# A change to a kernel

A Trainium2 kernel in Tile for eight cores. Each change is traced through the code before it is run; then its result is given, and at the end why.

## The inputs

From the reference program:

~~~python
D_MODEL = 2048
BATCH = 1
SEQ = 256
DEPTH = 1
D_MIX = D_MODEL
D_FOX = D_MIX // 2
D_HGRN = D_MIX - D_FOX
FOX_HEADS = 8
FOX_HEAD_DIM = D_FOX // FOX_HEADS
HGRN_EXPAND = 128
HGRN_HEADS = D_HGRN // HGRN_EXPAND
HGRN_DV = D_HGRN // HGRN_HEADS
D_FF = 5632
CONV_WIDTH = 3
PLE_DIM = 256
Q_BLOCK = 128
CHUNK = 64
EPS = 1e-6
OFF_FOX_K = D_FOX
OFF_FOX_V = 2 * D_FOX
OFF_FOX_F = 3 * D_FOX
OFF_HG_Q = OFF_FOX_F + FOX_HEADS
OFF_HG_F = OFF_HG_Q + D_HGRN
OFF_HG_I = OFF_HG_F + D_HGRN
OFF_HG_G = OFF_HG_I + D_HGRN
N_IN = OFF_HG_G + D_HGRN
kernel_name = 'fox_hgrn2_parallel_hybrid_block'
_drawn_inputs = setup_float32
def setup_float32(seed: int = 0) -> dict:
    key = jax.random.key(0)
    ks = jax.random.split(key, 20)
    f32 = jnp.float32
    def nrm(k, shape, fan_in):
        return jax.random.normal(k, shape, f32) * fan_in ** -0.5
    def gain(k, shape):
        return 1.0 + 0.01 * jax.random.normal(k, shape, f32)
    return {
        'x': jax.random.normal(ks[0], (BATCH, SEQ, D_MODEL), f32),
        'p': jax.random.normal(ks[1], (DEPTH, BATCH, SEQ, PLE_DIM), f32),
        'g_mix_pre': gain(ks[2], (DEPTH, D_MODEL)),
        'w_in': nrm(ks[3], (DEPTH, D_MODEL, N_IN), D_MODEL),
        'b_fox_f': jax.random.uniform(ks[4], (DEPTH, FOX_HEADS), f32, minval=1.0, maxval=4.0),
        'w_hgrn_lb': 0.1 * jax.random.normal(ks[5], (DEPTH, D_HGRN), f32),
        'g_hgrn_out': gain(ks[6], (DEPTH, HGRN_DV)),
        'w_out': nrm(ks[7], (DEPTH, D_MIX, D_MODEL), D_MIX),
        'g_mix_post': gain(ks[8], (DEPTH, D_MODEL)),
        'g_ffn_pre': gain(ks[9], (DEPTH, D_MODEL)),
        'w_up': nrm(ks[10], (DEPTH, D_MODEL, 2 * D_FF), D_MODEL),
        'conv_w': nrm(ks[11], (DEPTH, CONV_WIDTH, 2 * D_FF), CONV_WIDTH),
        'conv_b': 0.01 * jax.random.normal(ks[12], (DEPTH, 2 * D_FF), f32),
        'w_down': nrm(ks[13], (DEPTH, D_FF, D_MODEL), D_FF),
        'g_ffn_post': gain(ks[14], (DEPTH, D_MODEL)),
        'g_ple_in': gain(ks[15], (DEPTH, D_MODEL)),
        'w_ple_gate': nrm(ks[16], (DEPTH, D_MODEL, D_MODEL), D_MODEL),
        'w_ple_proj': nrm(ks[17], (DEPTH, PLE_DIM, D_MODEL), PLE_DIM),
        'g_ple_post': gain(ks[18], (DEPTH, D_MODEL)),
    }
def setup_float32(seed=0):
    import zlib
    import numpy as np
    out = dict(_drawn_inputs(seed))
    spreads = {}
    factors = {'g_mix_pre': 3.495,
     'g_hgrn_out': 34.377,
     'g_mix_post': 35.768,
     'g_ffn_pre': 40.4,
     'conv_b': 41.867,
     'g_ffn_post': 184.293,
     'g_ple_in': 175.018,
     'g_ple_post': 200.0}
    for name, (base, spread) in spreads.items():
        noise = np.random.default_rng([zlib.crc32(name.encode()), seed]).standard_normal(out[name].shape)
        drawn = base * np.exp(spread * noise) if base else spread * noise
        out[name] = __import__('jax').numpy.asarray(drawn.astype(out[name].dtype))
    for name, factor in factors.items():
        out[name] = (out[name] * factor).astype(out[name].dtype)
    return out
def setup_inputs():
    return {k: jnp.asarray(v).astype(jnp.bfloat16) for k, v in setup_float32(0).items()}
~~~

## The kernel

This version passes the check below.

~~~python
import numpy as np
import concourse.bass as bass
from concourse import mybir
ACTF = mybir.ActivationFunctionType
ALU = mybir.AluOpType
AX = mybir.AxisListType
BF = mybir.dt.bfloat16
HF = mybir.dt.float16
F32 = mybir.dt.float32
EPS = 1e-6
D = 2048
G8 = [list(range(8))]
HS = (64, 32, 16, 8, 4, 2, 1)
def input_shard_spec():
    a = ("core_a", "core_b", "hbm")
    return {
        "w_out": (None, None, a),
        "w_down": (None, a, None),
        "w_ple_gate": (None, None, a),
        "w_ple_proj": (None, None, a),
        "g_mix_post": (None, a),
        "g_ffn_pre": (None, a),
        "g_ffn_post": (None, a),
        "g_ple_in": (None, a),
        "g_ple_post": (None, a),
    }
def _constants():
    t = np.arange(128)
    s = t[:, None]
    cols = [s > t]
    for h in HS:
        mid = t - t % (2 * h) + h - 1
        lower = (t % (2 * h)) < h
        cols.append(np.where(lower, (s > t) & (s <= mid), (s > mid) & (s <= t)))
    cols.append(s <= t)
    cols.append(s < t)
    s32, t32 = np.arange(128)[:, None] % 32, np.arange(32)[None, :]
    for h in HS[2:]:
        same = (s32 // (2 * h)) == (t32 // (2 * h))
        cols.append(same & (s32 % (2 * h) < h) & (t32 % (2 * h) >= h))
    cols.append(s32 == t32)
    return np.concatenate(cols, axis=1).astype(np.uint8)
def kernel(tc, ins, outs):
    nc = tc.nc
    pid = nc.sync.partition_id()
    E = mybir.EngineType
    with (
        tc.sbuf_pool(name="sb", bufs=1) as sb,
        tc.sbuf_pool(name="wk", bufs=2) as wk,
        tc.psum_pool(name="ps", bufs=1) as pp,
        tc.manual_schedule(engines={E.PE, E.Activation, E.DVE, E.Pool, E.SP}),
    ):
        _body(tc, nc, ins, outs, pid, sb, wk, pp)
def _body(tc, nc, ins, outs, pid, sb, wk, pp):
    act, vec, pool, pe, sp = nc.scalar, nc.vector, nc.gpsimd, nc.tensor, nc.sync
    share = {"fs00": "w_hf", "fs01": "w_hf2", "fs10": "w_hq", "fs11": "w_hq2", "fr00": "w_q", "fr01": "w_q2",
             "fr10": "w_k", "fr11": "w_k2", "HP0": "Yh", "HP1": "w_if", "OT0": "w_o", "OT1": "hT0", "w_mx": "hT1",
             "w_g": "x", "aT0": "EB", "aT1": "EK", "eh": "w_hg", "ja0": "EB", "jv0": "EK", "ja1": "EQ", "jv1": "prod"}
    def S(name, shape, dt=BF):
        return sb.tile(shape, dt, name=name, tag=share.get(name, name))
    def W(name, shape, dt=BF):
        return wk.tile(shape, dt, name=name)
    def P(bank, name, shape, dt=F32):
        return pp.tile(shape, dt, name=name, tag=f"b{bank}")
    def mm(out, lhsT, rhs, start, stop):
        return pe.matmul(out, lhsT, rhs, start=start, stop=stop, skip_group_check=True)
    def after(inst, other):
        tc.add_manual_dep(inst.ins, other.ins.name,
                          mybir.DependencyInfo(mybir.DependencyClass.Sync, mybir.DependencyReason.DATA),
                          reason="placed by hand")
    epst = S("epst", [128, 1], F32)
    vec.memset(epst[:], EPS)
    def rsqrt(out, ssum, n):
        act.activation(out, ssum, ACTF.Ln, scale=1.0 / n, bias=epst[:])
        act.activation(out, out, ACTF.Exp, scale=-0.5)
    x = S("x", [128, 2, D])
    xsrc = ins["x"][0].rearrange("(a p) f -> p a f", p=128)
    act.dma_start(out=x[:, 0, :], in_=xsrc[:, 0, :])
    act.dma_start(out=x[:, 1, :], in_=xsrc[:, 1, :])
    act.preload_act_table_set("natural_log_exp_and_others")
    gv = S("gv", [21, 128])
    sp.dma_start(out=gv[0:16, :], in_=ins["g_mix_pre"][0].rearrange("(k f) -> k f", f=128))
    const = nc.inline_tensor(_constants(), name="mix_consts")
    cu8 = S("cu8", list(const.shape), mybir.dt.uint8)
    win = ins["w_in"][0].rearrange("(kt p) n -> p kt n", p=128)
    def load_in(name, off):
        t = [S(name, [128, 8, 128]), S(name + "2", [128, 8, 128])]
        for c in range(2):
            sp.dma_start(out=t[c][:], in_=win[:, 8 * c : 8 * c + 8, bass.ds(pid * 128 + off, 128)])
        return [t[k // 8][:, k % 8, :] for k in range(16)]
    w_hf = load_in("w_hf", 4104)
    sp.dma_start(out=cu8[:], in_=const[:, :])
    for i, n in enumerate(("g_ffn_pre", "g_ple_in")):
        sp.dma_start(out=gv[16 + 2 * i : 18 + 2 * i, :], in_=ins[n][0].rearrange("(k f) -> k f", f=128))
    sp.dma_start(out=gv[20:21, :], in_=ins["g_hgrn_out"][0:1, :])
    w_hq = load_in("w_hq", 3080)
    w_if = S("w_if", [128, 16, 129])
    sp.dma_start(out=w_if[:, :, 0:128], in_=win[:, :, bass.ds(pid * 128 + 5128, 128)])
    sp.dma_start(out=w_if[:, :, 128:129], in_=win[:, :, bass.ds(pid + 3072, 1)])
    bfox = S("bfox", [128, 1])
    sp.dma_start(out=bfox[:], in_=ins["b_fox_f"][0:1, bass.ds(pid, 1)].to_broadcast([128, 1]))
    w_q = load_in("w_q", 0)
    w_k = load_in("w_k", 1024)
    w_hg = load_in("w_hg", 6152)
    w_v = load_in("w_v", 2048)
    w_o = S("w_o", [128, 16, 256])
    sp.dma_start(out=w_o[:], in_=ins["w_out"][0].rearrange("(kt p) n -> p kt n", p=128))
    ident = S("ident", [128, 128])
    pool.memset(ident[:], 1.0)
    pool.affine_select(ident[:], ident[:], pattern=[[1, 128]], base=0, channel_multiplier=-1,
                       compare_op=ALU.is_equal, fill=0.0)
    identh = S("identh", [128, 128], HF)
    pool.tensor_copy(identh[:], ident[:])
    c_one = S("c_one", [128, 128])
    pool.memset(c_one[:], 1.0)
    onef = S("onef", [128, 128], F32)
    pool.memset(onef[:], 1.0)
    AT = S("AT", [128, 2, 128], HF)
    pool.memset(AT[:], 0.0)
    Yh = S("Yh", [128, 8, 256], HF)
    Yf = S("Yf", [128, 8, 256], HF)
    STm = [S(f"STm{b}", [128, 8, 3], F32) for b in range(2)]
    H = [S(f"H{b}", [128, 8, 256], HF) for b in range(2)]
    fs = [[S(f"fs{b}{p}", [128, 8, 128]) for p in range(2)] for b in range(2)]
    def gather(cc, sem, dst, src):
        inc = cc.remote_dma_broadcast_einops(dst, src, remote_sem=sem, repeat="R p f -> S p R f")
        cc.wait_inc(sem, inc, acquire=[dst])
    with tc.collective(replica_groups=G8, shared_outs=[Yh[:], Yf[:], STm[0][:], STm[1][:], H[0][:], H[1][:]],
                       sems=6) as cc:
        ss = S("ss", [128, 2, 2], F32)
        s0 = S("s0", [128, 2], F32)
        rx = S("rx", [128, 2], F32)
        pg = P(6, "pg", [128, 16], BF)
        pe.transpose(pg[:], gv[0:16, :], ident[0:16, 0:16])
        gT = S("gT", [128, 16], F32)
        for a in range(2):
            ja = S(f"ja{a}", [128, 1024])
            jv = S(f"jv{a}", [128, 1024])
            act.activation(ja[:], x[:, a, 0:1024], ACTF.Square, accum_out=ss[:, a, 0:1])
            vec.scalar_tensor_tensor(jv[:], x[:, a, 1024:2048], 1.0, x[:, a, 1024:2048], ALU.mult, ALU.mult,
                                     accum_out=ss[:, a, 1:2])
            if a == 0:
                vec.tensor_copy(gT[:], pg[:])
        hT0 = S("hT0", [128, 8, 256], HF)
        hT1 = S("hT1", [128, 8, 256], HF)
        hT = [(hT0, hT1)[k // 8][:, k % 8, :] for k in range(16)]
        ptx = [P(g, f"ptx{g}", [128, 4, 256], BF) for g in range(4)]
        for a in range(2):
            for kt in range(16):
                pe.transpose(ptx[kt // 4][:, kt % 4, 128 * a : 128 * a + 128], x[:, a, 128 * kt : 128 * kt + 128], ident[:])
        def evac(g):
            t = (hT0, hT1)[g // 2]
            k0 = 4 * (g % 2)
            if g % 2 == 0:
                vec.tensor_tensor(t[:, k0 : k0 + 4, :], ptx[g][:],
                                  gT[:, 4 * g : 4 * g + 4].unsqueeze(2).to_broadcast([128, 4, 256]), ALU.mult)
            else:
                for k in range(4):
                    act.activation(t[:, k0 + k, :], ptx[g][:, k, :], ACTF.Copy, scale=gT[:, 4 * g + k : 4 * g + k + 1])
        evac(0)
        evac(1)
        vec.tensor_tensor(s0[:], ss[:, :, 0], ss[:, :, 1], ALU.add)
        evac(2)
        evac(3)
        rsqrt(rx[:], s0[:], D)
        diag = S("diag", [128, 2, 128], F32)
        for a in range(2):
            pool.tensor_scalar(diag[:, a, :], ident[:], rx[:, a : a + 1], None, ALU.mult)
        cst = S("cst", [128, 1152])
        pool.tensor_copy(cst[:], cu8[:, 0:1152])
        c_seg = cst[:, 0:1024]
        c_pre = cst[:, 1024:1152]
        c_msk = S("c_msk", [128, 192])
        pool.tensor_copy(c_msk[:], cu8[:, 1280:1472])
        c_cau = S("c_cau", [128, 128])
        pool.tensor_scalar(c_cau[:], cu8[:, 1152:1280], -1e30, None, ALU.mult)
        bfx = S("bfx", [128, 1], F32)
        pool.tensor_copy(bfx[:], bfox[:])
        def tokmajor(bank, name, w, n):
            ps = P(bank, name, [128, 2, n])
            for kt in range(16):
                for b in range(2):
                    mm(ps[:, b, :], hT[kt][:, 128 * b : 128 * b + 128], w[kt], b == 0 and kt == 0, kt == 15)
            return ps
        def featmajor(bank, name, w):
            ps = P(bank, name, [128, 256])
            for kt in range(16):
                mm(ps[:], w[kt], hT[kt], kt == 0, kt == 15)
            return ps
        pz = tokmajor(4, "pz_hf", w_hf, 128)
        prB = P(6, "prB", [128, 2, 128])
        for a in range(2):
            mm(prB[:, a, :], onef[:], diag[:, a, :], True, True)
        rB = S("rB", [128, 256], F32)
        zt = S("zt", [128, 2, 128], F32)
        ab = S("ab", [128, 2, 128], F32)
        zm = S("zm", [128, 2, 128], F32)
        lf = S("lf", [128, 2, 128], HF)
        kk = S("kk", [128, 2, 128], HF)
        for b in range(2):
            vec.tensor_scalar(zt[:, b], pz[:, b], rx[:, b : b + 1], None, ALU.mult)
        act.activation(ab[:], zt[:], ACTF.Abs)
        act.activation(ab[:], ab[:], ACTF.Exp, scale=-1.0)
        act.activation(ab[:], ab[:], ACTF.Ln, bias=1.0)
        vec.tensor_scalar(zm[:], zt[:], 0.0, -1.0, ALU.max, ALU.mult)
        vec.tensor_copy(rB[:], prB[:].rearrange("p a t -> p (a t)"))
        vec.scalar_tensor_tensor(lf[:], zt[:], 0.0, ab[:], ALU.min, ALU.subtract)
        vec.tensor_tensor(zm[:], zm[:], ab[:], ALU.subtract)
        act.activation(kk[:], zm[:], ACTF.Exp)
        ps_hq = featmajor(7, "ps_hq", w_hq)
        qT = S("qT", [128, 2, 128], HF)
        vec.tensor_tensor(qT[:].rearrange("p b t -> p (b t)"), ps_hq[:], rB[:], ALU.mult)
        EB = S("EB", [128, 2, 8, 128], HF)
        for b in range(2):
            for c in range(2):
                pD = P(2 * b + c, f"pD{b}{c}", [128, 512])
                if b == 1 and c == 0:
                    mm(pD[:, 0:128], lf[:, b, :], c_pre, True, True)
                    mm(pD[:, 128:512], lf[:, b, :], c_seg[:, 128:512], True, True)
                else:
                    mm(pD[:], lf[:, b, :], c_seg[:, 512 * c : 512 * c + 512], True, True)
                act.activation(EB[:, b, 4 * c : 4 * c + 4, :].rearrange("p l t -> p (l t)"), pD[:], ACTF.Exp)
        pkT = P(4, "pkT", [128, 2, 128], HF)
        for b in range(2):
            pe.transpose(pkT[:, b, :], kk[:, b, :], identh[:])
        kT = S("kT", [128, 2, 128], HF)
        vec.tensor_copy(kT[:], pkT[:])
        EK = S("EK", [128, 2, 8, 128], HF)
        EQ = S("EQ", [128, 2, 8, 128], HF)
        for b in range(2):
            for c in range(2):
                for dst, src, skip in ((EK, kT, 1), (EQ, qT, 0)):
                    l0 = 1 if c == 0 and b == skip else 4 * c
                    l1 = 4 * c + 4
                    vec.tensor_tensor(dst[:, b, l0:l1, :], EB[:, b, l0:l1, :],
                                      src[:, b, :].unsqueeze(1).to_broadcast([128, l1 - l0, 128]), ALU.mult)
        pz_if = tokmajor(5, "pz_if", [w_if[:, k, :] for k in range(16)], 129)
        iv = S("iv", [128, 2, 128], HF)
        zf = S("zf", [128, 2], F32)
        fa = S("fa", [128, 2], F32)
        lff = S("lff", [128, 2], HF)
        for b in range(2):
            act.activation(iv[:, b], pz_if[:, b, 0:128], ACTF.Copy, scale=rx[:, b : b + 1])
        for b in range(2):
            vec.tensor_scalar(zf[:, b : b + 1], pz_if[:, b, 128:129], rx[:, b : b + 1], bfx[:], ALU.mult, ALU.add)
        act.activation(fa[:], zf[:], ACTF.Abs)
        act.activation(fa[:], fa[:], ACTF.Exp, scale=-1.0)
        act.activation(fa[:], fa[:], ACTF.Ln, bias=1.0)
        vec.tensor_scalar(zf[:], zf[:], 0.0, -1.0, ALU.min, ALU.mult)
        vec.tensor_tensor(lff[:], zf[:], fa[:], ALU.add)
        ps_q = featmajor(6, "ps_q", w_q)
        fq = S("fq", [128, 256], HF)
        vec.scalar_tensor_tensor(fq[:], ps_q[:], float(128 ** -0.5), rB[:], ALU.mult, ALU.mult)
        pAd = P(1, "pAd", [128, 2, 6, 32])
        for b in range(2):
            for g in range(4):
                sl = slice(32 * g, 32 * g + 32)
                mm(pAd[sl, b, 5, :], kT[:, b, sl], qT[:, b, sl], True, True)
                for l in range(5):
                    mm(pAd[sl, b, l, :], EK[:, b, 3 + l, sl], EQ[:, b, 3 + l, sl], True, True)
        pA = P(0, "pA", [128, 3, 128])
        for b in range(2):
            mm(pA[0:64, 1 + b, 64:128], EK[:, b, 1, 0:64], EQ[:, b, 1, 64:128], True, True)
            mm(pA[0:32, 1 + b, 32:64], EK[:, b, 2, 0:32], EQ[:, b, 2, 32:64], True, True)
            mm(pA[64:96, 1 + b, 96:128], EK[:, b, 2, 64:96], EQ[:, b, 2, 96:128], True, True)
        mm(pA[:, 0, :], EK[:, 0, 0, :], EQ[:, 1, 0, :], True, True)
        prod = S("prod", [128, 2, 192], F32)
        red = S("red", [128, 2, 32], F32)
        vec.tensor_tensor(prod[:], pAd[:].rearrange("p b l t -> p b (l t)"),
                          c_msk[:].unsqueeze(1).to_broadcast([128, 2, 192]), ALU.mult)
        vec.tensor_reduce(red[:], prod[:].rearrange("p b (l t) -> p b t l", l=6), AX.X, ALU.add)
        A01 = S("A01", [128, 128], HF)
        act.copy(AT[0:64, :, 64:128], pA[0:64, 1:3, 64:128])
        act.copy(AT[0:32, :, 32:64], pA[0:32, 1:3, 32:64])
        act.copy(AT[64:96, :, 96:128], pA[64:96, 1:3, 96:128])
        act.copy(A01[:], pA[:, 0, :])
        for g in range(4):
            sl = slice(32 * g, 32 * g + 32)
            (pool.tensor_copy if g == 0 else act.copy if g == 1 else vec.tensor_copy)(
                AT[sl, :, 32 * g : 32 * g + 32], red[sl, :, :])
        pS = P(3, "pS", [128, 384])
        bc = lambda b: lff[:, b : b + 1].to_broadcast([128, 128])
        mm(pS[:, 0:128], bc(0), c_pre, True, False)
        mm(pS[:, 128:256], bc(0), c_pre, False, False)
        mm(pS[:, 256:384], bc(0), c_one[:], False, False)
        mm(pS[:, 256:384], bc(1), c_pre, False, False)
        mm(pS[:, 0:128], ident[:], c_cau[:], False, False)
        mm(pS[:, 256:384], ident[:], c_cau[:], False, False)
        ps_k = featmajor(2, "ps_k", w_k)
        fk = S("fk", [128, 256], HF)
        vec.tensor_tensor(fk[:], ps_k[:], rB[:], ALU.mult)
        pO = P(0, "pO", [128, 2, 128])
        mm(pO[:, 0, :], iv[:, 0, :], AT[:, 0, :], True, True)
        mm(pO[:, 1, :], iv[:, 0, :], A01[:], False, False)
        mm(pO[:, 1, :], iv[:, 1, :], AT[:, 1, :], False, True)
        mm(pS[:, 0:128], fq[:, 0:128], fk[:, 0:128], False, True)
        mm(pS[:, 128:384], fq[:, 128:256], fk[:], False, True)
        osq = S("osq", [128, 256])
        pO_ = pO[:].rearrange("p b t -> p (b t)")
        act.activation(osq[:], pO_, ACTF.Square)
        pR = P(1, "pR", [128, 256])
        mm(pR[:], c_one[:], osq[:], True, True)
        nmx = S("nmx", [128, 2], F32)
        sm = S("sm", [128, 2], F32)
        Pr = S("Pr", [128, 384], HF)
        rng = (slice(0, 128), slice(128, 384))
        for b in range(2):
            vec.tensor_reduce(nmx[:, b : b + 1], pS[:, rng[b]], AX.X, ALU.max, negate=True)
        for b in range(2):
            act.activation(Pr[:, rng[b]], pS[:, rng[b]], ACTF.Exp, bias=nmx[:, b : b + 1], accum_out=sm[:, b : b + 1])
        vec.reciprocal(sm[:], sm[:])
        for b in range(2):
            vec.tensor_scalar(Pr[:, rng[b]], Pr[:, rng[b]], sm[:, b : b + 1], None, ALU.mult)
        ro = S("ro", [128, 256], F32)
        act.activation(ro[:], pR[:], ACTF.Ln, scale=1.0 / 128, bias=epst[:])
        pg2 = P(6, "pg2", [128, 21], BF)
        pe.transpose(pg2[:], gv[:], ident[0:21, 0:21])
        gT2 = S("gT2", [128, 5], F32)
        vec.tensor_copy(gT2[:], pg2[:, 16:21])
        ps_hg = featmajor(4, "ps_hg", w_hg)
        pPT = P(5, "pPT", [128, 3, 128], HF)
        for j in range(3):
            pe.transpose(pPT[:, j, :], Pr[:, 128 * j : 128 * j + 128], identh[:])
        PT = S("PT", [128, 3, 128], HF)
        gg = S("gg", [128, 256], F32)
        ge = S("ge", [128, 256], F32)
        vec.tensor_tensor(gg[:], ps_hg[:], rB[:], ALU.mult)
        act.activation(ge[:], gg[:], ACTF.Abs)
        act.activation(ge[:], ge[:], ACTF.Exp, scale=-1.0)
        act.activation(ge[:], ge[:], ACTF.Ln, bias=1.0)
        vec.tensor_copy(PT[:], pPT[:])
        gs = S("gs", [128, 256], F32)
        vec.scalar_tensor_tensor(gs[:], gg[:], gT2[:, 4:5], pO_, ALU.mult, ALU.mult)
        vec.scalar_tensor_tensor(ge[:], gg[:], 0.0, ge[:], ALU.min, ALU.subtract)
        vec.scalar_tensor_tensor(ro[:], ro[:], -0.5, ge[:], ALU.mult, ALU.add)
        act.activation(ro[:], ro[:], ACTF.Exp)
        yhg = S("yhg", [128, 256], HF)
        vec.tensor_tensor(yhg[:], gs[:], ro[:], ALU.mult)
        gather(cc, cc.sems[0], Yh[:], yhg[:])
        pz_v = tokmajor(7, "pz_v", w_v, 128)
        vv = S("vv", [128, 2, 128], HF)
        for b in range(2):
            act.activation(vv[:, b], pz_v[:, b], ACTF.Copy, scale=rx[:, b : b + 1])
        pY = P(2, "pY", [128, 2, 128])
        mm(pY[:, 0, :], vv[:, 0, :], PT[:, 0, :], True, True)
        mm(pY[:, 1, :], vv[:, 0, :], PT[:, 1, :], False, False)
        mm(pY[:, 1, :], vv[:, 1, :], PT[:, 2, :], False, True)
        yfx = S("yfx", [128, 256], HF)
        y_done = vec.tensor_copy(yfx[:], pY[:].rearrange("p b t -> p (b t)"))
        gather(cc, cc.sems[1], Yf[:], yfx[:])
        def load(gate, out, in_):
            d = sp.dma_start(out=out, in_=in_)
            after(d, gate)
        w_u = S("w_u", [128, 16, 2, 704])
        usrc = ins["w_up"][0].rearrange("(kt p) n -> p kt n", p=128)
        def load_u(gate, q0, q1):
            for q in range(q0, q1):
                k = 2 * (q // 2)
                load(gate, w_u[:, k : k + 2, q % 2, :], usrc[:, k : k + 2, bass.ds(pid * 704 + 5632 * (q % 2), 704)])
        xo = S("xo", [128, 2, 256])
        load(y_done, xo[:], xsrc[:, :, bass.ds(pid * 256, 256)])
        gp = {n: S(n, [128, 256]) for n in ("g_mix_post", "g_ffn_post", "g_ple_post")}
        load(y_done, gp["g_mix_post"][:], ins["g_mix_post"][0:1, :].to_broadcast([128, 256]))
        load_u(y_done, 0, 2)
        cwr = S("cwr", [8, 704])
        for half in range(2):
            cols = bass.ds(pid * 704 + 5632 * half, 704)
            load(y_done, cwr[3 * half : 3 * half + 3, :], ins["conv_w"][0][:, cols])
            load(y_done, cwr[6 + half : 7 + half, :], ins["conv_b"][0:1, cols])
        pt = S("pt", [128, 2, 256])
        load(y_done, pt[:], ins["p"][0, 0].rearrange("(a p) f -> p a f", p=128))
        w_pr = S("w_pr", [128, 2, 256])
        load(y_done, w_pr[:], ins["w_ple_proj"][0].rearrange("(k p) n -> p k n", p=128))
        load_u(y_done, 2, 4)
        def stats(b, name, src, gpost, res):
            st = S(f"st_{name}{b}", [128, 3], F32)
            mg = S(f"mg_{name}{b}", [128, 256], F32)
            j1, j2, j3 = (W(f"j{i}", [128, 256]) for i in range(3))
            m = vec.tensor_tensor(mg[:], src, gpost, ALU.mult)
            act.activation(j1[:], src, ACTF.Square, accum_out=st[:, 0:1])
            vec.scalar_tensor_tensor(j2[:], mg[:], 2.0, res, ALU.mult, ALU.mult, accum_out=st[:, 1:2])
            act.activation(j3[:], mg[:], ACTF.Square, accum_out=st[:, 2:3])
            return st, mg, m
        def post_rstd(b, name, ST):
            rd = S(f"rd_{name}{b}", [128, 3], F32)
            r = S(f"r_{name}{b}", [128, 2], F32)
            vec.tensor_reduce(rd[:], ST[:].rearrange("p r f -> p f r"), AX.X, ALU.add)
            rsqrt(r[:, 0:1], rd[:, 0:1], D)
            return rd, r
        def pre_rstd(b, name, rd, r, ssq):
            q = S(f"q_{name}{b}", [128, 1], F32)
            vec.scalar_tensor_tensor(q[:], rd[:, 2:3], r[:, 0:1], rd[:, 1:2], ALU.mult, ALU.add)
            vec.scalar_tensor_tensor(q[:], q[:], r[:, 0:1], ssq, ALU.mult, ALU.add)
            rsqrt(r[:, 1:2], q[:], D)
            return q
        def residual(b, name, mg, r, res, dt=F32):
            h = S(f"h_{name}{b}", [128, 256], dt)
            vec.scalar_tensor_tensor(h[:], mg[:], r[:, 0:1], res, ALU.mult, ALU.add)
            return h
        def featurize(b, name, t, gpre, bank, dt, idn):
            pT = P(bank, f"pT_{name}{b}", [128, 2, 128], dt)
            o = S(f"o_{name}{b}", [128, 2, 128], dt)
            for m in range(2):
                pe.transpose(pT[:, m, :], t[:, 128 * m : 128 * m + 128], idn[:])
            d = vec.tensor_tensor(o[:], pT[:], gpre.unsqueeze(2).to_broadcast([128, 2, 128]), ALU.mult)
            return o, d
        def project(b):
            pM = P(5 + b, f"pM{b}", [128, 256])
            for half, Y in ((1, Yh), (0, Yf)):
                for k in range(8):
                    mm(pM[:], Y[:, k, 128 * b : 128 * b + 128], w_o[:, 8 * half + k, :],
                       half == 1 and k == 0, half == 0 and k == 7)
            st, mg, m = stats(b, "m", pM[:], gp["g_mix_post"][:], xo[:, b, :])
            gather(cc, cc.sems[2 + b], STm[b][:], st[:])
            return mg, m
        def mix_norm(b, mg, rd, r):
            q = pre_rstd(b, "m", rd, r, s0[:, b : b + 1])
            h = residual(b, "m", mg, r, xo[:, b, :])
            hn = S(f"hn{b}", [128, 256], HF)
            vec.tensor_scalar(hn[:], h[:], r[:, 1:2], None, ALU.mult)
            o, d = featurize(b, "m", hn, gT2[:, 0:2], 5 + b, HF, identh)
            gather(cc, cc.sems[4 + b], H[b][:], o[:].rearrange("p m t -> p (m t)"))
            return h, q, d
        mg0, m0 = project(0)
        load_u(m0, 4, 8)
        rd0, r0 = post_rstd(0, "m", STm[0])
        mg1, m1 = project(1)
        h1, q1 = [None] * 2, [None] * 2
        h1[0], q1[0], d0 = mix_norm(0, mg0, rd0, r0)
        load_u(d0, 8, 16)
        pcw = P(0, "pcw", [128, 6, 8], BF)
        for j in range(5):
            pe.transpose(pcw[:, j, :], cwr[:, 128 * j : 128 * j + 128], ident[0:8, 0:8])
        pe.transpose(pcw[0:64, 5, :], cwr[:, 640:704], ident[0:8, 0:8])
        pe.transpose(pcw[64:128, 5, :], cwr[:, 640:704], ident[0:8, 0:8])
        rd1, r1 = post_rstd(1, "m", STm[1])
        cw = S("cw", [128, 11, 4], F32)
        cwp = cw[:, 0:10, :].rearrange("p (j two) f -> p two j f", two=2)
        h1[1], q1[1], d1 = mix_norm(1, mg1, rd1, r1)
        for half in range(2):
            vec.tensor_copy(cwp[:, half, :, 0:3], pcw[:, 0:5, 3 * half : 3 * half + 3])
            vec.tensor_copy(cwp[:, half, :, 3:4], pcw[:, 0:5, 6 + half : 7 + half])
            sl = slice(64 * half, 64 * half + 64)
            vec.tensor_copy(cw[sl, 10, 0:3], pcw[sl, 5, 3 * half : 3 * half + 3])
            vec.tensor_copy(cw[sl, 10, 3:4], pcw[sl, 5, 6 + half : 7 + half])
        w_d = S("w_d", [128, 6, D])
        dsrc = ins["w_down"][0]
        for j in range(6):
            n = 64 if j == 5 else 128
            load(d1, w_d[0:n, j, :], dsrc[128 * j : 128 * j + n, :])
        w_g = S("w_g", [128, 16, 256])
        gsrc = ins["w_ple_gate"][0].rearrange("(kt p) n -> p kt n", p=128)
        for q in range(2):
            load(d1, w_g[:, 8 * q : 8 * q + 8, :], gsrc[:, 8 * q : 8 * q + 8, :])
        for n in ("g_ffn_post", "g_ple_post"):
            load(d1, gp[n][:], ins[n][0:1, :].to_broadcast([128, 256]))
        w_mx = S("w_mx", [128, 16, 128])
        for q in range(8):
            for half in range(2):
                pool.tensor_copy(w_mx[:, 2 * q : 2 * q + 2, 64 * half : 64 * half + 64],
                                 w_u[:, 2 * q : 2 * q + 2, half, 640:704])
    hal = S("hal", [128, 11, 2], F32)
    hc = S("hc", [128, 11, 2], F32)
    hm = S("hm", [128, 11], F32)
    aT = [S(f"aT{b}", [128, 6, 128]) for b in range(2)]
    ubank = ((0, 1, 2), (3, 4, 7))
    NS = (4, 4, 3)
    pU = [[P(ubank[b][i], f"pU{b}{i}", [128, 4, 128]) for i in range(3)] for b in range(2)]
    def up_mm(b, slot, kt):
        w = w_mx[:, kt, :] if slot == 10 else w_u[:, kt, slot % 2, 128 * (slot // 2) : 128 * (slot // 2) + 128]
        mm(pU[b][slot // 4][:, slot % 4, :], w, H[b][:, kt // 2, 128 * (kt % 2) : 128 * (kt % 2) + 128],
           kt == 0 and slot % 4 == 0, kt == 15)
    def up(b, KO):
        for kt in range(KO):
            for slot in range(10):
                up_mm(b, slot, kt)
        for i in range(3):
            for kt in range(KO, 16):
                for slot in range(4 * i, min(4 * i + 4, 10)):
                    up_mm(b, slot, kt)
        for kt in range(16):
            up_mm(b, 10, kt)
    def conv(b, i):
        n = NS[i]
        if b == 0:
            vec.tensor_copy(hal[:, 4 * i : 4 * i + n, :], pU[0][i][:, 0:n, 126:128])
        for slot in range(4 * i, 4 * i + n):
            u = pU[b][i][:, slot % 4, :]
            cb = W(f"cb{slot % 2}", [128, 128], F32)
            act.activation(cb[:], u, ACTF.Identity, scale=cw[:, slot, 2:3], bias=cw[:, slot, 3:4])
            vec.scalar_tensor_tensor(cb[:, 1:128], u[:, 0:127], cw[:, slot, 1:2], cb[:, 1:128], ALU.mult, ALU.add)
            vec.scalar_tensor_tensor(cb[:, 2:128], u[:, 0:126], cw[:, slot, 0:1], cb[:, 2:128], ALU.mult, ALU.add)
            if b == 1:
                vec.tensor_tensor(cb[:, 0:2], cb[:, 0:2], hc[:, slot, :], ALU.add)
            if slot == 10:
                um = W("um", [64, 128], F32)
                vec.tensor_copy(um[:], cb[64:128, :])
                sg = W("sg", [128, 128], F32)
                act.activation(sg[0:64, :], cb[0:64, :], ACTF.Silu)
                pool.tensor_tensor(aT[b][0:64, 5, :], sg[0:64, :], um[:], ALU.mult)
            elif slot % 2 == 0:
                sg = W("sg", [128, 128], F32)
                act.activation(sg[:], cb[:], ACTF.Silu)
            else:
                pool.tensor_tensor(aT[b][:, slot // 2, :], sg[:], cb[:], ALU.mult)
    up(0, 12)
    ppT = P(5, "ppT", [128, 2, 256], BF)
    for k in range(2):
        for a in range(2):
            pe.transpose(ppT[:, k, 128 * a : 128 * a + 128], pt[:, a, 128 * k : 128 * k + 128], ident[:])
    pT = S("pT", [128, 2, 256])
    vec.tensor_copy(pT[:], ppT[:])
    act.preload_act_table_set("silu_and_others")
    for i in range(3):
        conv(0, i)
    pool.tensor_tensor(hc[:, :, 0], hal[:, :, 1], cw[:, :, 1], ALU.mult)
    pool.tensor_tensor(hm[:], hal[:, :, 0], cw[:, :, 0], ALU.mult)
    pool.tensor_tensor(hc[:, :, 0], hc[:, :, 0], hm[:], ALU.add)
    pool.tensor_tensor(hc[:, :, 1], hal[:, :, 1], cw[:, :, 0], ALU.mult)
    up(1, 12)
    pE = P(6, "pE", [128, 2, 256])
    for b in range(2):
        for k in range(2):
            mm(pE[:, b, :], pT[:, k, 128 * b : 128 * b + 128], w_pr[:, k, :], b == 0 and k == 0, b == 1 and k == 1)
    eh = S("eh", [128, 2, 256], F32)
    act.copy(eh[:], pE[:])
    fr = [[S(f"fr{b}{p}", [128, 8, 128]) for p in range(2)] for b in range(2)]
    STf = [S(f"STf{b}", [128, 8, 3], F32) for b in range(2)]
    HP = [S(f"HP{b}", [128, 8, 256]) for b in range(2)]
    STz = [S(f"STz{b}", [128, 8, 1], F32) for b in range(2)]
    OT = [S(f"OT{b}", [128, 8, 256]) for b in range(2)]
    dbank = ((0, 1, 2, 5), (3, 4, 7, 6))
    flat = [t[:] for u in (fr[0], fr[1], STf, HP, STz, OT) for t in u]
    with tc.collective(replica_groups=G8, shared_outs=flat, sems=12) as cc:
        def down(b, c):
            pd = P(dbank[b][c], f"pd{b}{c}", [128, 8, 64])
            for j in range(6):
                np_ = 64 if j == 5 else 128
                mm(pd[:].rearrange("p r f -> p (r f)"), aT[b][0:np_, j, :],
                   w_d[0:np_, j, :].rearrange("p (r q f) -> p q r f", r=8, q=4)[:, c], j == 0, j == 5)
            return pd
        def evacuate(b, c, pd):
            c2 = 64 * (c % 2)
            (act.copy if c % 2 else vec.tensor_copy)(fs[b][c // 2][:, :, c2 : c2 + 64], pd[:])
            if c % 2:
                p = c // 2
                sem = cc.sems[2 * b + p]
                inc = cc.remote_dma_broadcast_einops(fr[b][p][:], fs[b][p][:], remote_sem=sem,
                                                     rearrange="R P S F -> S P R F")
                cc.wait_inc(sem, inc, acquire=[fr[b][p][:]])
        def reduced(b):
            pF = P(dbank[b][0], f"pF{b}", [128, 256])
            for p in range(2):
                for r in range(8):
                    mm(pF[:, 128 * p : 128 * p + 128], ident[:], fr[b][p][:, r, :], p == 0 and r == 0, r == 7)
            return pF
        def ff_stats(b, pF):
            st, mg, _ = stats(b, "f", pF[:], gp["g_ffn_post"][:], h1[b][:])
            gather(cc, cc.sems[4 + b], STf[b][:], st[:])
            return mg
        def ple_in(b, mg):
            rd, r = post_rstd(b, "f", STf[b])
            hb = residual(b, "fb", mg, r, h1[b][:], BF)
            pre_rstd(b, "f", rd, r, q1[b][:])
            o, _ = featurize(b, "f", hb, gT2[:, 2:4], dbank[b][1], BF, ident)
            gather(cc, cc.sems[6 + b], HP[b][:], o[:].rearrange("p m t -> p (m t)"))
            h2 = residual(b, "f", mg, r, h1[b][:])
            return h2, r
        def ple_mm(b):
            pG = P(dbank[b][2], f"pG{b}", [128, 256])
            for kt in range(16):
                mm(pG[:], HP[b][:, kt // 2, 128 * (kt % 2) : 128 * (kt % 2) + 128], w_g[:, kt, :], kt == 0, kt == 15)
            return pG
        def ple_gate(b, pG, r):
            t = S(f"t_z{b}", [128, 256], F32)
            u = S(f"u_z{b}", [128, 256], F32)
            z = S(f"z{b}", [128, 256], F32)
            jz = W("j0", [128, 256])
            st = S(f"st_z{b}", [128, 1], F32)
            act.activation(t[:], pG[:], ACTF.Abs, scale=r[:, 1:2])
            vec.tensor_scalar(u[:], pG[:], r[:, 1:2], 0.0, ALU.mult, ALU.min)
            act.activation(t[:], t[:], ACTF.Exp, scale=-1.0)
            act.activation(t[:], t[:], ACTF.Ln, bias=1.0)
            vec.tensor_tensor(t[:], u[:], t[:], ALU.subtract)
            act.activation(t[:], t[:], ACTF.Exp)
            vec.tensor_tensor(z[:], t[:], eh[:, b, :], ALU.mult)
            act.activation(jz[:], z[:], ACTF.Square, accum_out=st[:])
            gather(cc, cc.sems[8 + b], STz[b][:], st[:])
            vec.tensor_tensor(z[:], z[:], gp["g_ple_post"][:], ALU.mult)
            return z
        def finish(b, z, h2):
            rd = S(f"rd_z{b}", [128, 1], F32)
            r = S(f"r_z{b}", [128, 1], F32)
            ot = S(f"ot{b}", [128, 256])
            vec.tensor_reduce(rd[:], STz[b][:].rearrange("p r f -> p f r"), AX.X, ALU.add)
            rsqrt(r[:], rd[:], D)
            vec.scalar_tensor_tensor(ot[:], z[:], r[:], h2[:], ALU.mult, ALU.add)
            gather(cc, cc.sems[10 + b], OT[b][:], ot[:])
            sp.dma_start(out=outs[0][0][128 * b : 128 * b + 128, :], in_=OT[b][:].rearrange("p r f -> p (r f)"))
        conv(1, 0)
        conv(1, 1)
        pdA = [down(0, c) for c in range(4)]
        evacuate(0, 0, pdA[0])
        evacuate(0, 1, pdA[1])
        conv(1, 2)
        act.preload_act_table_set("natural_log_exp_and_others")
        evacuate(0, 2, pdA[2])
        evacuate(0, 3, pdA[3])
        pdB = [down(1, 0), down(1, 1)]
        evacuate(1, 0, pdB[0])
        evacuate(1, 1, pdB[1])
        pF0 = reduced(0)
        pdB += [down(1, 2), down(1, 3)]
        mgA = ff_stats(0, pF0)
        evacuate(1, 2, pdB[2])
        evacuate(1, 3, pdB[3])
        h2A, rA = ple_in(0, mgA)
        pF1 = reduced(1)
        mgB = ff_stats(1, pF1)
        pGA = ple_mm(0)
        h2B, rB_ = ple_in(1, mgB)
        zA = ple_gate(0, pGA, rA)
        pGB = ple_mm(1)
        finish(0, zA, h2A)
        zB = ple_gate(1, pGB, rB_)
        finish(1, zB, h2B)
~~~

## The check

Each version is built for the chip and then run in the instruction-level simulator with its race detector on. The run must end, and the outputs must be finite and agree with the reference within bounds. A version can fail by a data race, a semaphore race, a deadlock, NaN or inf, wrong values, a read of memory that it has not written, or a refusal by the build. The simulator fills memory that was never written with NaN and refuses most reads of bytes that still belong to an earlier tile. Tile gives a tile its slot at its first write; tiles of one tag take their slots in the order in which the code first writes them, while other ready work may be reordered; a deadlock over slots is found when the kernel is built. The race detector takes semaphore waits and drains, with what follows from them, as order. Queue order serves between TensorE's matmuls and transposes, except in the row-tile case below; on another engine it does not order a compute instruction's write after an earlier compute instruction's read, whatever the distance. It also counts as data races, when nothing orders them, two engines on one PSUM bank and 32-partition quadrant, reads included; two matmuls from different row tiles of one tiling mode into one bank and quadrant; and two Pool instructions in which different Q7 cores both read or both write the same 16 partitions, the cores being counted from each operand's start partition. A wait on an engine's compute instruction covers its earlier compute instructions. Most reads of SBUF or PSUM bytes last written under another tensor's name are refused, padding included.

## Change 1, to the kernel above

~~~diff
--- before.py
+++ after.py
@@ -55,7 +55,8 @@
     act, vec, pool, pe, sp = nc.scalar, nc.vector, nc.gpsimd, nc.tensor, nc.sync
     share = {"fs00": "w_hf", "fs01": "w_hf2", "fs10": "w_hq", "fs11": "w_hq2", "fr00": "w_q", "fr01": "w_q2",
              "fr10": "w_k", "fr11": "w_k2", "HP0": "Yh", "HP1": "w_if", "OT0": "w_o", "OT1": "hT0", "w_mx": "hT1",
-             "w_g": "x", "aT0": "EB", "aT1": "EK", "eh": "w_hg", "ja0": "EB", "jv0": "EK", "ja1": "EQ", "jv1": "prod"}
+             "w_g": "x", "aT0": "EB", "aT1": "EK", "eh": "w_hg", "ja0": "EB", "jv0": "EK", "ja1": "EQ", "jv1": "prod",
+             "uc0": "EQ", "uc1": "hT0", "cb0": "w_v", "cb1": "w_v2"}
     def S(name, shape, dt=BF):
         return sb.tile(shape, dt, name=name, tag=share.get(name, name))
     def W(name, shape, dt=BF):
@@ -480,29 +481,34 @@
                     up_mm(b, slot, kt)
         for kt in range(16):
             up_mm(b, 10, kt)
-    def conv(b, i):
+    cbs = {}
+    def conv_head(b, i):
         n = NS[i]
+        lo = 4 * i
+        uc = S(f"uc{(3 * b + i) % 2}", [128, 4, 128], F32)
+        cb = S(f"cb{(3 * b + i) % 2}", [128, 4, 128], F32)
+        cbs[b, i] = cb
+        act.copy(uc[:, 0:n, :], pU[b][i][:, 0:n, :])
+        for s in range(n):
+            act.activation(cb[:, s, :], uc[:, s, :], ACTF.Identity, scale=cw[:, lo + s, 2:3], bias=cw[:, lo + s, 3:4])
         if b == 0:
-            vec.tensor_copy(hal[:, 4 * i : 4 * i + n, :], pU[0][i][:, 0:n, 126:128])
-        for slot in range(4 * i, 4 * i + n):
-            u = pU[b][i][:, slot % 4, :]
-            cb = W(f"cb{slot % 2}", [128, 128], F32)
-            act.activation(cb[:], u, ACTF.Identity, scale=cw[:, slot, 2:3], bias=cw[:, slot, 3:4])
-            vec.scalar_tensor_tensor(cb[:, 1:128], u[:, 0:127], cw[:, slot, 1:2], cb[:, 1:128], ALU.mult, ALU.add)
-            vec.scalar_tensor_tensor(cb[:, 2:128], u[:, 0:126], cw[:, slot, 0:1], cb[:, 2:128], ALU.mult, ALU.add)
-            if b == 1:
-                vec.tensor_tensor(cb[:, 0:2], cb[:, 0:2], hc[:, slot, :], ALU.add)
-            if slot == 10:
-                um = W("um", [64, 128], F32)
-                vec.tensor_copy(um[:], cb[64:128, :])
-                sg = W("sg", [128, 128], F32)
-                act.activation(sg[0:64, :], cb[0:64, :], ACTF.Silu)
-                pool.tensor_tensor(aT[b][0:64, 5, :], sg[0:64, :], um[:], ALU.mult)
-            elif slot % 2 == 0:
-                sg = W("sg", [128, 128], F32)
-                act.activation(sg[:], cb[:], ACTF.Silu)
-            else:
-                pool.tensor_tensor(aT[b][:, slot // 2, :], sg[:], cb[:], ALU.mult)
+            pool.tensor_copy(hal[:, lo : lo + n, :], uc[:, 0:n, 126:128])
+        for s in range(n):
+            vec.scalar_tensor_tensor(cb[:, s, 1:128], uc[:, s, 0:127], cw[:, lo + s, 1:2], cb[:, s, 1:128], ALU.mult, ALU.add)
+            vec.scalar_tensor_tensor(cb[:, s, 2:128], uc[:, s, 0:126], cw[:, lo + s, 0:1], cb[:, s, 2:128], ALU.mult, ALU.add)
+        if b == 1:
+            vec.tensor_tensor(cb[:, 0:n, 0:2], cb[:, 0:n, 0:2], hc[:, lo : lo + n, :], ALU.add)
+    def conv_tail(b, i):
+        cb = cbs[b, i]
+        sg = W("sg", [128, 2, 128], F32)
+        act.activation(sg[:], cb[:, 0 : 3 : 2, :], ACTF.Silu)
+        if i == 2:
+            um = W("um", [64, 128], F32)
+            vec.tensor_copy(um[:], cb[64:128, 2, :])
+            pool.tensor_tensor(aT[b][:, 4, :], sg[:, 0, :], cb[:, 1, :], ALU.mult)
+            vec.tensor_tensor(aT[b][0:64, 5, :], sg[0:64, 1, :], um[:], ALU.mult)
+        else:
+            pool.tensor_tensor(aT[b][:, 2 * i : 2 * i + 2, :], sg[:], cb[:, 1:4:2, :], ALU.mult)
     up(0, 12)
     ppT = P(5, "ppT", [128, 2, 256], BF)
     for k in range(2):
@@ -511,8 +517,12 @@
     pT = S("pT", [128, 2, 256])
     vec.tensor_copy(pT[:], ppT[:])
     act.preload_act_table_set("silu_and_others")
-    for i in range(3):
-        conv(0, i)
+    conv_head(0, 0)
+    conv_head(0, 1)
+    conv_tail(0, 0)
+    conv_head(0, 2)
+    conv_tail(0, 1)
+    conv_tail(0, 2)
     pool.tensor_tensor(hc[:, :, 0], hal[:, :, 1], cw[:, :, 1], ALU.mult)
     pool.tensor_tensor(hm[:], hal[:, :, 0], cw[:, :, 0], ALU.mult)
     pool.tensor_tensor(hc[:, :, 0], hc[:, :, 0], hm[:], ALU.add)
@@ -597,13 +607,16 @@
             vec.scalar_tensor_tensor(ot[:], z[:], r[:], h2[:], ALU.mult, ALU.add)
             gather(cc, cc.sems[10 + b], OT[b][:], ot[:])
             sp.dma_start(out=outs[0][0][128 * b : 128 * b + 128, :], in_=OT[b][:].rearrange("p r f -> p (r f)"))
-        conv(1, 0)
-        conv(1, 1)
+        conv_head(1, 0)
+        conv_head(1, 1)
+        conv_tail(1, 0)
+        conv_head(1, 2)
+        conv_tail(1, 1)
+        conv_tail(1, 2)
+        act.preload_act_table_set("natural_log_exp_and_others")
         pdA = [down(0, c) for c in range(4)]
         evacuate(0, 0, pdA[0])
         evacuate(0, 1, pdA[1])
-        conv(1, 2)
-        act.preload_act_table_set("natural_log_exp_and_others")
         evacuate(0, 2, pdA[2])
         evacuate(0, 3, pdA[3])
         pdB = [down(1, 0), down(1, 1)]
~~~

### Trace

1. The diff, hunk by hunk.
- `share`: new entries `uc0`→`EQ`, `uc1`→`hT0`, `cb0`→`w_v`, `cb1`→`w_v2`, all in pool `sb` with bufs=1.
- `conv` is split into `conv_head` and `conv_tail`. ScalarE copies `pU[b][i]` whole to `uc`, the taps read `uc`, `hal` is written by Pool, and `cb` holds up to four slots.
- `conv_tail` does one Silu over two slots, and multiplies on Pool (VectorE for the half slot).
- The b=0 calls are skewed: head 0, head 1, tail 0, head 2, tail 1, tail 2.
- The b=1 calls, inside the second collective, are skewed likewise, and the one for i=2 is moved ahead of `down(0, c)`. The table preload moves with it.

2. Sizes. `uc` is 4·128·4 = 2048 B per partition. `EQ` is 2·8·128·2 = 4096 B and `hT0` is 8·256·2 = 4096 B. `cb` is 2048 B and `w_v` is 8·128·2 = 2048 B. Every new tile fits its tag. In `wk`, `sg` grows by 512 B per buffer while the two `cb` tags go, so space does not grow.

3. Indices. For i=0, `cb[:, 0:3:2]` is s=0,2 (slots 0,2) and `cb[:, 1:4:2]` is slots 1,3. The result goes to `aT[:, 0:2]`, matching the old `slot // 2`. For i=1, slots 4,6 times 5,7 go to `aT[:, 2:4]`. For i=2, n=3: slots 8 and 10 pass Silu, slot 9 multiplies into `aT[:, 4]`, and rows 64-127 of slot 10 go through `um` into `aT[0:64, 5]`. Silu on the upper rows of slot 10 is wasted but finite. `cb[:, 3]` is unwritten for i=2 and is not read. The arithmetic agrees with the removed block.

4. Does any operand break an engine rule? Pool reads `uc`, `sg`, `cb`, `hal`, all SBUF, so the Trainium skill's ban on GpSimd in PSUM (PSUM page) is respected. In `vec.tensor_tensor(aT[b][0:64, 5, :], sg[0:64, 1, :], um[:], ...)` both inputs start at partition 0. The Pool instructions all start at partition 0 over 128 partitions, so each core keeps its own 16. No fault here.

5. PSUM. `act.copy(uc..., pU[b][i]...)` is now the only reader of each `pU` bank. For b=0 the banks are 0,1,2, for b=1 they are 3,4,7; `down(0, c)` uses 0,1,2,5. Bank 5 was `ppT`, evacuated to `pT`. Bank reuse follows the ScalarE copies through Tile's tile dependency, and the earlier VectorE reads of `pU` are gone. This makes release earlier, not later.

6. `hal`: Pool writes it per head, then Pool forms `hc`; `hc` reaches VectorE in `conv_head(1, i)` after the four Pool lines. All three `hal` pieces (0-3, 4-7, 8-10) are written before `hc`. Closed by the order of the calls.

7. The `cb` rotation. Index (3b+i)%2 gives cb0, cb1, cb0, cb1, cb0, cb1. The third first write, in `conv_head(0, 2)`, follows `conv_tail(0, 0)`, the last reader of the first `cb0`. `conv_head(1, 0)` takes `cb1` after `conv_tail(0, 1)`; `conv_head(1, 2)` takes `cb1` after `conv_tail(1, 0)`. The first tenants `w_v`, `w_v2` are last read by `tokmajor(7, "pz_v", w_v, 128)`. No cycle on these tags.

8. The `EQ` tag. The order is `ja1`, `EQ`, then `uc0` for (0,0), (0,2), (1,1). `EQ` is last read by the `pA`/`pAd` matmuls. No later tenant exists. It closes.

9. The `hT0` tag. Its tenants are `hT0`, `uc1` for (0,1), (1,0), (1,2), and `OT1`. The pool has bufs=1, so they succeed one another. `hT0` is last read by `pz_v`, well before `conv_head(0, 1)`. The first `uc1` is last read by the taps of `conv_head(0, 1)`. So far the slot is free before the collective.

10. Where does `OT1` come in? `OT = [S(f"OT{b}", ...)]` is created before `with tc.collective(replica_groups=G8, shared_outs=flat, sems=12) as cc:`, and `flat` holds `OT[1][:]`. A tile in `shared_outs` is a landing place for remote writes from the seven peers. A peer may send once this core has signalled ready, so the natural point at which the slot must be taken, and earlier tenants gone, is the entry of the collective. In the kernel before the change, every tag that a shared output shares with another tile (`w_q`, `w_q2`, `w_k`, `w_k2`, `Yh`, `w_if`, `w_o`, `hT0`) has no other tenant first written after that entry.

11. After the change, inside the collective, `conv_head(1, 0)` computes (3+0)%2 = 1 and first writes a new `uc1` with `act.copy(uc[:, 0:n, :], ...)`. `conv_head(1, 2)` computes 5%2 = 1 and does it again. If `OT1` took the slot at entry, this `uc1` needs the release of `OT1`. The last access of `OT1` is the output DMA in `finish(1, zB, h2B)`.

12. Does that release depend on `uc1`? `finish(1)` needs `z`, which needs `pGB`, `HP[1]`, `STf[1]`, `pF1`, `fr[1]`, `down(1, c)`, `aT[1]`, and `aT[1]` needs `conv_tail(1, 0)`, which needs `cb` computed from this `uc1`. Also `act.copy` for `uc1` stands ahead of all later ScalarE work on a queue held in program order by `manual_schedule`. The cycle closes: `uc1` waits for `OT1`, and `OT1` for `uc1`. One tag slot cannot hold both.

13. Could the entry leave the slot alone, with `OT1` first written by its own `gather` in `finish(1)`? Then the order would be `uc1`, `uc1`, `uc1`, `OT1`, and peers' data would arrive only after they wait on `STz[1]` data from this core, itself after the `uc1` reads. That reading would pass. The collective's internals are not printed, but a ready signal given for `shared_outs` at entry speaks against it.

14. Tables. Silu ends with `conv_tail(1, 2)`, then the preload of `natural_log_exp_and_others`; the later ScalarE `copy`, `Square`, `Abs`, `Ln`, `Exp` fit it. The ScalarE page of the Trainium skill lists copy and identity as filler in every set. Nothing wrong there.

15. Weighing. Arithmetic, banks, engines and the tags `EQ`, `w_v`, `w_v2` close. The remaining fault is tag `hT0`, shared between `uc1` of the second half and the landing tile `OT1`, which the collective claims at its entry. It would be certain on every schedule and met at the build as a deadlock over slots. The residual doubt is the exact moment at which a shared output takes its slot.

Verdict before the run: it deadlocks (chance of passing: 30 in 100).

### Result

The version deadlocked.

~~~text
concourse.bass_interp.DeadlockException: Deadlock detected!
Tile uc1_1250 (needed by I-1252, InstTensorCopy from kernel.py::491) is waiting for a slot of tag 'hT0' of pool 'sb' (bufs=1); all of that tag's slots are held by OT1_1247.
If the tiles on a line above must be live at the same time, raise bufs= for their tag or give some of them another tag.
Core 0, ins I-1253, InstActivation from kernel.py::493 deadlocked waiting for instruction I-1252, InstTensorCopy from kernel.py::491 to complete in instruction I-1253
Core 0, ins I-1254, InstActivation from kernel.py::493 deadlocked waiting for instruction I-1252, InstTensorCopy from kernel.py::491 to complete in instruction I-1254
Core 0, ins I-1254, InstActivation from kernel.py::493 deadlocked waiting for instruction I-1253, InstActivation from kernel.py::493 to start in instruction I-1254
Core 0, ins I-1255, InstActivation from kernel.py::493 deadlocked waiting for instruction I-1254, InstActivation from kernel.py::493 to start in instruction I-1255
Core 0, ins I-1257, InstTensorScalarPtr from kernel.py::497 deadlocked waiting for instruction I-1253, InstActivation from kernel.py::493 to complete in instruction I-1257
Core 0, ins I-1257, InstTensorScalarPtr from kernel.py::497 deadlocked waiting for instruction I-1252, InstTensorCopy from kernel.py::491 to complete in instruction I-1257
Core 0, ins I-1258, InstTensorScalarPtr from kernels/tile_own_bacc153
~~~

## Trying a fix

Steps 10 to 12 found it: OT1_1247 holds tag 'hT0' from the collective's entry, and uc1_1250, written by copy I-1252 of conv_head(1, 0), waits for it. uc1 needs 2048 B elsewhere: tag "prod", sized by jv1, has no later tenant. The message is cut after I-1258.

~~~diff
--- before.py
+++ after.py
@@ -57,5 +57,5 @@
              "fr10": "w_k", "fr11": "w_k2", "HP0": "Yh", "HP1": "w_if", "OT0": "w_o", "OT1": "hT0", "w_mx": "hT1",
              "w_g": "x", "aT0": "EB", "aT1": "EK", "eh": "w_hg", "ja0": "EB", "jv0": "EK", "ja1": "EQ", "jv1": "prod",
-             "uc0": "EQ", "uc1": "hT0", "cb0": "w_v", "cb1": "w_v2"}
+             "uc0": "EQ", "uc1": "prod", "cb0": "w_v", "cb1": "w_v2"}
     def S(name, shape, dt=BF):
         return sb.tile(shape, dt, name=name, tag=share.get(name, name))
~~~

Tag "prod" then carries jv1, prod and the three uc1 tiles; prod's last reader is the reduce into red, and each uc1 ends with its taps, before the next one's copy is due. The tag stays at 2048 B, so no space is added, and hT0 returns to hT0 and OT1. The cb, sg and EQ rotations recount without a cycle. What remains is a fault in the new Pool or strided operands that the deadlock hid. Chance of passing: 88 in 100.

The patched version passed the check.

The pass confirms that moving `uc1` off tag `hT0` removes the deadlock and that no second fault stood behind it for this check; the patched version was not run on a chip. The patch cures the fault and gives up no part of the change. The try's "each uc1 ends with its taps" is incomplete for the b=0 tile: the Pool copy into `hal` also reads it, so its release waits for that copy too. When the slot was taken is not shown.

## Why change 1 failed

The message names the holder, `OT1_1247`, and the waiter, `uc1_1250`; the code shows that the last use of `OT1` depends on `uc1`. The deciding rule is that with `bufs=1` a tag's slot stays with its holder until that holder is released, and a tile that the release depends on cannot wait for it. That the shared output takes the slot at the collective's entry is the likely reading. Before the change `OT1` was safe because no other tile of its tag was first written after that entry; the convolution scratch lay in pool `wk`.

On a chip. The build stops while the instructions are being ordered, so no program exists and nothing reaches a chip.

The trace in hindsight. The forecast was right, and by the real cause. Steps 10 to 12 decided it, and they hold.

Step 10's moment of taking the slot and step 13's alternative rested on the collective's unprinted internals. The message settles that the shared tile held the slot before the scratch could get it; it does not show at what moment. Step 9 names only the taps as the last readers of the first `uc1`; the Pool copy into `hal` reads that tile too, and the release waits for both. This did not bear on the verdict.

The patched version, which changes only this tag, supports steps 2 to 8 and 14 as far as the simulator shows. No second fault was named.

To carry over. When a new scratch tile is given an existing tag with one buffer, check whether any tile of that tag is in a collective's `shared_outs`, and whether the scratch is first written inside that collective while the shared tile's last use depends on it.
